# A change to a kernel

A Trainium2 kernel in Tile. Each change is traced through the code before it is run; then its result is given, and at the end why.

## The inputs

From the reference program:

~~~python
D_MODEL = 1024
BATCH = 1
SEQ = 512
DEPTH = 2
N_MIXERS = 2
N_LAYERS_A = (DEPTH + 1) // 2
N_LAYERS_B = DEPTH // 2
A_HEADS = 4
A_QK_DIM = D_MODEL // (2 * A_HEADS)
A_V_DIM = D_MODEL // A_HEADS
A_CHUNK = 128
A_HQ = A_HEADS * A_QK_DIM
A_HV = A_HEADS * A_V_DIM
A_IN_COLS = 2 * A_HQ + 2 * A_HV + 2 * A_HEADS
B_HEADS = 8
B_HEAD_DIM = D_MODEL // (2 * B_HEADS)
B_V_DIM = 2 * B_HEAD_DIM
B_ROT_DIM = B_HEAD_DIM // 4
ROPE_THETA = 500000.0
Q_BLOCK = 128
B_IN_COLS = 3 * D_MODEL
N_EXPERTS = 16
N_GROUPS = 4
EXPERTS_PER_GROUP = N_EXPERTS // N_GROUPS
TOP_K = 2
D_EXPERT = 512
MOE_BLOCK = 128
EPS = 1e-6
kernel_name = "hybrid_mlstm_diffattn_grouped_moe"
_drawn_inputs = setup_inputs
def setup_inputs(seed: int = 0) -> dict:
    key = jax.random.key(seed)
    ks = jax.random.split(key, 24)
    f32 = jnp.float32
    nrm = lambda k, shape, s: jax.random.normal(k, shape, f32) * s
    offs = jax.random.randint(ks[2], (BATCH, 1), 0, 4096, dtype=jnp.int32)
    positions = offs + jnp.arange(SEQ, dtype=jnp.int32)[None, :]
    f_bias = jnp.linspace(3.0, 6.0, A_HEADS, dtype=f32)[None, :] + nrm(ks[8], (N_LAYERS_A, A_HEADS), 0.1)
    i_bias = nrm(ks[9], (N_LAYERS_A, A_HEADS), 0.1)
    return {
        "x": nrm(ks[0], (BATCH, SEQ, D_MODEL), 1.0),
        "c": nrm(ks[1], (BATCH, D_MODEL), 1.0),
        "positions": positions,
        "norm1": 1.0 + nrm(ks[3], (DEPTH, D_MODEL), 0.02),
        "norm2": 1.0 + nrm(ks[4], (DEPTH, D_MODEL), 0.02),
        "w_ada": nrm(ks[5], (DEPTH, D_MODEL, 6 * D_MODEL), 0.5 * D_MODEL ** -0.5),
        "b_ada": nrm(ks[6], (DEPTH, 6 * D_MODEL), 0.02),
        "a_w_in": nrm(ks[7], (N_LAYERS_A, D_MODEL, A_IN_COLS), D_MODEL ** -0.5),
        "a_b_if": jnp.concatenate([i_bias, f_bias], axis=-1),
        "a_h_norm": 1.0 + nrm(ks[10], (N_LAYERS_A, A_HV), 0.02),
        "a_w_out": nrm(ks[11], (N_LAYERS_A, A_HV, D_MODEL), A_HV ** -0.5),
        "b_w_in": nrm(ks[12], (N_LAYERS_B, D_MODEL, B_IN_COLS), D_MODEL ** -0.5),
        "b_q_norm": 1.0 + nrm(ks[13], (N_LAYERS_B, B_HEAD_DIM), 0.02),
        "b_k_norm": 1.0 + nrm(ks[14], (N_LAYERS_B, B_HEAD_DIM), 0.02),
        "b_lam_q1": nrm(ks[15], (N_LAYERS_B, B_HEAD_DIM), 0.1),
        "b_lam_k1": nrm(ks[16], (N_LAYERS_B, B_HEAD_DIM), 0.1),
        "b_lam_q2": nrm(ks[17], (N_LAYERS_B, B_HEAD_DIM), 0.1),
        "b_lam_k2": nrm(ks[18], (N_LAYERS_B, B_HEAD_DIM), 0.1),
        "b_o_norm": 1.0 + nrm(ks[19], (N_LAYERS_B, B_V_DIM), 0.02),
        "b_w_out": nrm(ks[20], (N_LAYERS_B, D_MODEL, D_MODEL), D_MODEL ** -0.5),
        "w_router": nrm(ks[21], (D_MODEL, N_EXPERTS), D_MODEL ** -0.5),
        "router_bias": nrm(ks[22], (N_EXPERTS,), 0.01),
        "moe_w_gu": nrm(ks[23], (DEPTH, N_EXPERTS, D_MODEL, 2 * D_EXPERT), D_MODEL ** -0.5),
        "moe_w_down": nrm(jax.random.fold_in(key, 99), (DEPTH, N_EXPERTS, D_EXPERT, D_MODEL), D_EXPERT ** -0.5),
    }
def setup_inputs(seed=0):
    import zlib
    import numpy as np
    out = dict(_drawn_inputs(seed))
    spreads = {}
    factors = {'norm1': 2.78,
     'a_h_norm': 3.254,
     'b_q_norm': 8.0,
     'b_k_norm': 8.0,
     'b_lam_q1': 2.977,
     'b_lam_k1': 3.399,
     'b_lam_q2': 3.238,
     'b_lam_k2': 4.015,
     'b_o_norm': 5.079}
    for name, (base, spread) in spreads.items():
        noise = np.random.default_rng([zlib.crc32(name.encode()), seed]).standard_normal(out[name].shape)
        drawn = base * np.exp(spread * noise) if base else spread * noise
        out[name] = __import__('jax').numpy.asarray(drawn.astype(out[name].dtype))
    for name, factor in factors.items():
        out[name] = (out[name] * factor).astype(out[name].dtype)
    return out
~~~

## The kernel

This version passes the check below. Parts that the changes do not touch are left out, as marked.

~~~python
import math
from contextlib import ExitStack
from itertools import chain
import numpy as np
import concourse.bass as bass
import concourse.tile as tile
from concourse import mybir
from concourse.bass import ds
from concourse._compat import with_exitstack
F32 = mybir.dt.float32
F32R = mybir.dt.float32r
BF16 = mybir.dt.bfloat16
I32 = mybir.dt.int32
AF = mybir.ActivationFunctionType
ALU = mybir.AluOpType
AX = mybir.AxisListType
PSUM = bass.MemoryType.PSUM
DRAM = bass.MemoryType.DRAM
P = 128
S = 512
D = 1024
NT = S // P
NK = D // P
EPS = 1e-6
NEG = -1e30
AH = 4
ADV = 256
AQK = 512
BH = 8
BHD = 64
ROPE_HALF = 8
ROPE_THETA = 500000.0
NE = 16
EPG = 4
DE = 512
OOB = 1 << 20
N_RAW = 3
N_RAW2 = 7
N_RAW3 = 3
MAGIC = 12582912.0
# ... lines 41 to 44 left out
def trunk(ctx, tc, x, c, positions, norm1, norm2, w_ada, b_ada, a_w_in, a_b_if, a_h_norm, a_w_out,
# ... lines 46 to 48 left out
    V, A, T, G, SP = nc.vector, nc.scalar, nc.tensor, nc.gpsimd, nc.sync
    const = ctx.enter_context(tc.tile_pool(name="const", bufs=1))
    raws = ctx.enter_context(tc.tile_pool(name="raws", bufs=N_RAW))
    wsp = ctx.enter_context(tc.tile_pool(name="wsp", bufs=3))
    small = ctx.enter_context(tc.tile_pool(name="small", bufs=2))
    dram = ctx.enter_context(tc.tile_pool(name="dram", bufs=1, space=DRAM))
    ps_mm = ctx.enter_context(tc.tile_pool(name="ps_mm", bufs=4, space=PSUM))
    ps_y = ctx.enter_context(tc.tile_pool(name="ps_y", bufs=2, space=PSUM))
    ps_t = ctx.enter_context(tc.tile_pool(name="ps_t", bufs=2, space=PSUM))
    def mm_tile(name):
        return ps_mm.tile([P, 512], F32, tag="mm", name=name)
    def y_tile(name):
        return ps_y.tile([P, 512], F32, tag="y", name=name)
    def t_tile(name):
        return ps_t.tile([P, 512], F32, tag="t", name=name)
    queue = []
    clock = [0, 0]
    def later(delay, fn):
        clock[1] += 1
        queue.append((clock[0] + delay * 1.5, clock[1], fn))
    def run_first():
        first = min(queue, key=lambda q: q[:2])
        queue.remove(first)
        first[2]()
    def step(most=2):
        clock[0] += 1
        for _ in range(most):
            if queue and min(q[0] for q in queue) <= clock[0]:
                run_first()
    def drain():
        while queue:
            clock[0] = max(clock[0], min(q[0] for q in queue))
            run_first()
    live = {}
    def take(what, most):
        while live.get(what, 0) >= most:
            run_first()
        live[what] = live.get(what, 0) + 1
    def give(what):
        live[what] -= 1
    xt = []
    for t in range(NT):
        x_t = const.tile([P, D], F32, name=f"x{t}")
        SP.dma_start(x_t, x[0, t * P:(t + 1) * P, :])
        xt.append(x_t)
    jp = const.tile([P, P], F32, name="jp")
    G.iota(jp, pattern=[[1, P]], base=0, channel_multiplier=-1, allow_small_or_imprecise_dtypes=True)
    ident = const.tile([P, P], F32, name="ident")
    V.tensor_scalar(ident, jp, 0.0, None, op0=ALU.is_equal)
    before = const.tile([P, P], BF16, name="before")
    V.tensor_scalar(before, jp, 0.0, None, op0=ALU.is_gt)
    maskT = const.tile([P, P], F32, name="maskT")
    V.tensor_scalar(maskT, jp, 0.0, NEG, op0=ALU.is_lt, op1=ALU.mult)
    maskW = const.tile([P, S], F32, name="maskW")
    V.memset(maskW[:, 0:S - P], 0.0)
    V.tensor_scalar(maskW[:, S - P:], jp, 0.0, NEG, op0=ALU.is_gt, op1=ALU.mult)
    ones_b = const.tile([P, P], BF16, name="ones_b")
    V.memset(ones_b, 1.0)
    ones_f = const.tile([P, P], F32, name="ones_f")
    V.memset(ones_f, 1.0)
    nhalf = const.tile([P, 16], F32, name="nhalf")
    V.memset(nhalf, -0.5)
    upto_f = const.tile([P, P], F32, name="upto_f")
    V.tensor_scalar(upto_f, jp, 0.0, None, op0=ALU.is_ge)
    with tc.tile_pool(name="start", bufs=1) as start:
        vrow = start.tile([P, P], F32, name="vrow")
# ... lines 115 to 117 left out
        vrow2 = start.tile([16, P], F32, name="vrow2")
        A.dma_start(vrow2, norm2.rearrange("l (r p) -> (l r) p", p=P))
        pv = t_tile("pv")
        T.transpose(pv[:, 0:120], vrow[0:120, :], ident[0:120, 0:120])
        T.transpose(pv[:, 128:144], vrow2, ident[0:16, 0:16])
    vcol = const.tile([P, 144], F32, name="vcol")
# ... lines 124 to 128 left out
    cact = const.tile([P, NK], F32, name="cact")
    A.activation(cact, vcol[:, 96:104], AF.Silu)
    wrt = const.tile([P, NK, NE], F32, name="wrt")
    rbias = const.tile([P, NE], F32, name="rbias")
    eidx = const.tile([P, 2, NE], F32, name="eidx")
    left = const.tile([P, EPG, EPG], F32, name="left")
    jidx = const.tile([1, 8, NE], F32, name="jidx")
    val = const.tile([P, NT, 2, 2], I32, name="val")
    marks = const.tile([P, NT, 2, 3], F32, name="marks")
    slot = const.tile([P, P], F32, name="slot")
    lists, h2ds, yds = [], [], []
    for l in range(2):
        lists.append(dram.tile([S * NE, 2], I32, name=f"list{l}"))
        h2ds.append(dram.tile([S, D], F32, name=f"h2d{l}"))
        yds.append(dram.tile([2 * S, D], F32, name=f"yd{l}"))
    def moe_constants():
        fill = room[0].tile([P, P], I32, name="fill")
        G.memset(fill, OOB)
        G.dma_start(wrt, w_router.rearrange("(k p) e -> p k e", p=P))
        G.dma_start(rbias, router_bias.rearrange("(o e) -> o e", o=1).to_broadcast([P, NE]))
        G.iota(eidx, pattern=[[0, 2], [1, NE]], base=0, channel_multiplier=0, allow_small_or_imprecise_dtypes=True)
        G.iota(left, pattern=[[1, EPG], [-1, EPG]], base=0, channel_multiplier=0, allow_small_or_imprecise_dtypes=True)
        V.tensor_scalar(left, left, 0.0, None, op0=ALU.is_gt)
        G.iota(jidx, pattern=[[1, 8], [0, NE]], base=0, channel_multiplier=0, allow_small_or_imprecise_dtypes=True)
        G.iota(val[:, :, :, 0], pattern=[[2 * P, NT], [1, 2]], base=0, channel_multiplier=2)
        G.iota(val[:, :, :, 1], pattern=[[P, NT], [0, 2]], base=0, channel_multiplier=1)
        small_ints = dict(allow_small_or_imprecise_dtypes=True)
        G.iota(marks[:, :, :, 0], pattern=[[1, NT], [0, 2]], base=1, channel_multiplier=0, **small_ints)
        G.iota(marks[:, :, :, 1], pattern=[[0, NT], [1, 2]], base=0, channel_multiplier=2, **small_ints)
        G.iota(marks[:, :, :, 2], pattern=[[0, NT], [0, 2]], base=0, channel_multiplier=1, **small_ints)
        G.iota(slot, pattern=[[1, P]], base=0, channel_multiplier=0, **small_ints)
        for l in range(2):
            G.dma_start(lists[l].rearrange("(p f) two -> p (f two)", p=P), fill)
    def load(src, a, n, name, where=None):
        pool, tag, bufs = where or (raws, "raw", N_RAW)
        raw = pool.tile([P, a, n], F32, tag=tag, name=name, bufs=bufs)
        SP.dma_start(raw, src)
        return raw
    def split(raw, a, n, name):
        hi = wsp.tile([P, a, n], F32R, tag="whi", name=name + "h")
        lo = wsp.tile([P, a, n], F32R, tag="wlo", name=name + "l")
        A.activation(hi, raw, AF.Copy)
        V.tensor_tensor(lo, raw, hi.bitcast(F32), op=ALU.subtract)
        return hi, lo
    def triple(p0, p1, xh, xl, hi, lo, first, last):
        hi, lo = hi.rearrange("p o n -> p (o n)"), lo.rearrange("p o n -> p (o n)")
        T.matmul(p0, xh, hi[:, 0:512], start=first, stop=False)
        T.matmul(p1, xh, hi[:, 512:], start=first, stop=False)
        T.matmul(p0, xh, lo[:, 0:512], start=False, stop=False)
        T.matmul(p1, xh, lo[:, 512:], start=False, stop=False)
        T.matmul(p0, xl, hi[:, 0:512], start=False, stop=last)
        T.matmul(p1, xl, hi[:, 512:], start=False, stop=last)
    wk = lambda w: w.rearrange("(k p) n -> p k n", p=P)
    room = [None, 2, []]
    mod = const.tile([P, 2, 6, NK], F32, name="mod")
    def ada(l, j):
        if room[2]:
            room[2].pop()()
        acc = room[0].tile([P, D], F32, tag="acc", name=f"acc{l}{j}", bufs=room[1])
        for ch in range(4):
# ... lines 189 to 200 left out
    def ada_sums(l, j, acc):
        ps = t_tile(f"psada{l}{j}")
        for k in range(NK):
            T.matmul(ps[:, k:k + 1], acc[:, k * P:(k + 1) * P], ones_f[:, 0:1], start=True, stop=True)
        V.tensor_tensor(mod[:, l, j], ps[:, 0:NK], badc[:, l, j], op=ALU.add)
    def ada_half(l, hf, where):
        accs = []
        for i, j in enumerate((1, 0)):
            acc = room[0].tile([P, D], F32, tag="acc", name=f"acc{l}{j}{hf}", bufs=2)
# ... lines 210 to 221 left out
        def sums():
            ps = t_tile(f"psada{l}{hf}")
            for i in range(2):
                for k in range(4):
                    T.matmul(ps[:, (1 - i) * 4 + k:(1 - i) * 4 + k + 1], accs[i][:, k * P:(k + 1) * P],
                             ones_f[:, 0:1], start=True, stop=True)
            c4 = slice(hf * 4, hf * 4 + 4)
            V.tensor_tensor(mod[:, l, 0:2, c4], ps[:, 0:8].rearrange("p (j k) -> p j k", j=2), badc[:, l, 0:2, c4],
                            op=ALU.add)
        return sums
    def modulation_parts(l):
        for i, j in (((0, 2), (0, 3), (0, 4), (0, 5), (1, 0), (1, 1)), ((1, 2), (1, 3), (1, 4), (1, 5)))[l]:
            yield from ada(i, j)
    def modscale(l, j, nrm, name):
        a = small.tile([P, NK], F32, tag="modscale", name=name, bufs=4)
        V.tensor_scalar(a, mod[:, l, j], 1.0, None, op0=ALU.add)
        V.tensor_tensor(a, a, nrm, op=ALU.mult)
        return a
    def rowbcast(dst, col):
        for hf in range(2):
            ps = t_tile("psrow")
            for k in range(4):
                T.transpose(ps[:, k * P:(k + 1) * P], col[:, hf * 4 + k:hf * 4 + k + 1].to_broadcast([P, P]), ident)
            A.activation(dst[:, hf * 512:(hf + 1) * 512], ps, AF.Copy)
    def rstd_of(src, ncol, count, name):
        r = small.tile([P, ncol], F32, tag=f"rstd{ncol}", name=name, bufs=4)
        V.tensor_scalar(r, src, 1.0 / count, EPS, op0=ALU.mult, op1=ALU.add)
        G.tensor_tensor(r, r, nhalf[:, 0:ncol], op=ALU.pow)
        return r
    def normed(t, xn, name, on=V):
        ss = small.tile([P, 1], F32, tag="ss", name="ss" + name, bufs=4)
        A.activation(xn, xt[t], AF.Square, accum_out=ss)
        r = rstd_of(ss, 1, D, "r" + name)
        if on is A:
            A.activation(xn, xt[t], AF.Copy, scale=r)
        else:
            on.tensor_scalar(xn, xt[t], r, None, op0=ALU.mult)
        return xn
    def normed_T(l, pool):
        xn4 = pool.tile([P, NT, D + 4], F32, tag="xn", name=f"xn4{l}")
        xT = pool.tile([P, NK, S], F32, tag="xnT", name=f"xnT{l}")
# ... lines 263 to 275 left out
    def modulated(l, xT, hhi, hlo, kts=range(NK)):
        k0, k1 = kts[0], kts[-1] + 1
        a1 = small.tile([P, NK], F32, tag="modscale", name=f"a1_{l}{k0}", bufs=4)
        V.tensor_scalar(a1[:, k0:k1], mod[:, l, 1, k0:k1], 1.0, None, op0=ALU.add)
        V.tensor_tensor(a1[:, k0:k1], a1[:, k0:k1], n1c[:, l, k0:k1], op=ALU.mult)
        sh = mod[:, l, 0]
        for kt in kts:
            V.tensor_scalar(xT[:, kt], xT[:, kt], a1[:, kt:kt + 1], sh[:, kt:kt + 1], op0=ALU.mult, op1=ALU.add)
            A.activation(hhi[:, kt], xT[:, kt], AF.Copy)
            V.tensor_tensor(hlo[:, kt], xT[:, kt], hhi[:, kt].bitcast(F32), op=ALU.subtract)
    def rows_to_T(row, t, dhi, dlo, name):
        for hf in range(2):
            ps = t_tile(f"{name}{hf}")
            for k in range(4):
                kt = hf * 4 + k
                T.transpose(ps[:, k * P:(k + 1) * P], row[:, kt * P:(kt + 1) * P], ident)
            pv3 = ps.rearrange("p (k t) -> p k t", k=4)
            dh = dhi[:, hf * 4:hf * 4 + 4, t * P:(t + 1) * P]
            A.activation(dh, pv3, AF.Copy)
            V.tensor_tensor(dlo[:, hf * 4:hf * 4 + 4, t * P:(t + 1) * P], pv3, dh.bitcast(F32), op=ALU.subtract)
    def strip(w, col0, name, mix, n=512):
        a = 1024 // n
        for k0 in range(0, NK, 2 * a):
            raw = load(wk(w[k0 * P:(k0 + 2 * a) * P, col0:col0 + n]), 2 * a, n, f"{name}w{k0}")
            for k in (0, a):
                yield k0 + k, split(raw[:, k:k + a], a, n, f"{name}s{k0 + k}")
                next(mix, None)
    def proj_rows(hhi, hlo, w, col0, evac, name, mix, n=512):
        ps = [mm_tile(f"{name}p{t}")[:, 0:n] for t in range(NT)]
        for kt0, (hi, lo) in strip(w, col0, name, mix, n):
# ... lines 306 to 317 left out
        ps = [mm_tile(f"{name}p{h}") for h in range(4)]
        for kt0, (hi, lo) in strip(w, col0, name, mix):
# ... lines 320 to 329 left out
    def residual(t, n0, ps, grow):
        tmp = small.tile([P, 512], F32, tag="restmp", name="restmp", bufs=1)
        V.tensor_tensor(tmp, ps, grow[:, n0:n0 + 512], op=ALU.mult)
        V.tensor_tensor(xt[t][:, n0:n0 + 512], xt[t][:, n0:n0 + 512], tmp, op=ALU.add)
    def out_proj(l, half, grow, hi, lo, w_out, mods, done):
        ts = (2 * half, 2 * half + 1)
        ps = {(t, n): mm_tile(f"po{l}{t}{n}") for t in ts for n in range(2)}
        parts = {}
        def products(t, kt):
            triple(ps[t, 0], ps[t, 1], hi[:, kt, t * P:(t + 1) * P], lo[:, kt, t * P:(t + 1) * P],
                   *parts[kt], kt == 0, kt == NK - 1)
            if kt == NK - 1:
                for n in range(2):
                    residual(t, n * 512, ps[t, n], grow)
                done(t)
            step()
        for ch in range(4):
# ... lines 347 to 358 left out
    def mlstm(outer, mods):
        w_in = a_w_in[0]
        hhi = outer.tile([P, NK, S], F32R, tag="hhi", name="hhi")
        hlo = outer.tile([P, NK, S], F32R, tag="hlo", name="hlo")
        with ExitStack() as st:
            pool = st.enter_context(tc.tile_pool(name="mls", bufs=1))
# ... lines 365 to 368 left out
            def second_half():
                sums = ada_half(0, 1, ((pool, "h8", 2), (pool, "h8", 2), None, None))
                yield
                sums()
                modulated(0, xT, hhi, hlo, range(4, 8))
                yield
            wg_raw = pool.tile([P, NK, 2 * AH], F32, name="wg_raw")
            G.dma_start(wg_raw, wk(w_in[:, 3072:3080]))
            bif = pool.tile([P, 2 * AH], F32, name="bif")
            G.dma_start(bif, a_b_if[0:1, :].to_broadcast([P, 2 * AH]))
            hn = pool.tile([P, D], F32, name="hn")
            G.dma_start(hn, a_h_norm[0:1, :].to_broadcast([P, D]))
            later(12, moe_constants)
            gt = lambda name: pool.tile([P, NT, AH], F32, name=name)
            NCH = NT * AH
            av, wv, ie, dec, enm, nm, b, bl = (gt(n) for n in ("av", "wv", "ie", "dec", "enm", "nm", "b", "bl"))
            as4 = lambda ps, o: ps[:, o:o + NCH].rearrange("p (t h) -> p t h", t=NT)
            def gates_split():
                wg = pool.tile([P, NK, 4 * AH], F32R, name="wg")
                G.tensor_copy(wg[:, :, 0:8], wg_raw)
                G.tensor_tensor(wg[:, :, 8:16], wg_raw, wg[:, :, 0:8].bitcast(F32), op=ALU.subtract)
                later(8, lambda: gates_logits(wg))
            def gates_logits(wg):
                psg = t_tile("psg")
                for kt in range(NK):
                    T.matmul(psg[0:16], wg[:, kt], hhi[:, kt], start=kt == 0, stop=False)
                    T.matmul(psg[0:16], wg[:, kt], hlo[:, kt], start=False, stop=kt == NK - 1)
                gT = pool.tile([16, S], F32, name="gT")
                A.activation(gT, psg[0:16], AF.Copy)
                later(2, lambda: gates_turn(gT))
            def gates_turn(gT):
# ... lines 400 to 403 left out
                ga = pool.tile([P, NT, 2 * AH], F32, name="ga")
# ... lines 405 to 418 left out
            def gates_sums(ig, lf):
                psb = t_tile("psb")
                lf2 = lf.rearrange("p t h -> p (t h)")
                T.matmul(psb[:, 0:NCH], upto_f, lf2, start=True, stop=True)
                T.matmul(psb[:, NCH:2 * NCH], ones_f, lf2, start=True, stop=True)
                V.tensor_copy(b, as4(psb, 0))
                V.tensor_copy(bl, as4(psb, NCH))
                V.tensor_tensor(av, ig, b, op=ALU.subtract)
                later(3, gates_rows)
            def gates_rows():
                psa = t_tile("psa")
                T.transpose(psa[0:NCH, 0:P], av.rearrange("p t h -> p (t h)"), ident)
                ar = pool.tile([NCH, P], F32, name="ar")
                cm = pool.tile([NCH, P], F32, name="cm")
                V.tensor_copy(ar, psa[0:NCH, 0:P])
                V.tensor_tensor_scan(cm, ar, ar, NEG, op0=ALU.max, op1=ALU.max)
                later(3, lambda: gates_cols(cm))
            def gates_cols(cm):
# ... lines 437 to 440 left out
                mp = pool.tile([P, NT + 1, AH], F32, name="mp")
# ... lines 442 to 457 left out
            qT = pool.tile([P, AH, S], F32, tag="qT", name="qT")
            kT = pool.tile([P, AH, S], F32, tag="kT", name="kT")
# ... lines 460 to 465 left out
            va = pool.tile([P, NT, AH, ADV + 1], F32, tag="xn", name="va")
            V.memset(va[:, :, :, ADV:ADV + 1], 1.0)
            hrows = [pool.tile([P, 2, D], F32, tag="h8", name=f"hrow{q}", bufs=2) for q in range(2)]
            hrow = lambda t: hrows[t // 2][:, t % 2]
            core = pool.tile([P, NK, S], F32, tag="xnT", name="core").rearrange("p k s -> p (k s)")
            W = 2 * (ADV + 1)
# ... lines 472 to 476 left out
            def prep(g, i):
# ... lines 478 to 483 left out
                dT = pool.tile([P, 2, P], F32, tag="dT", name=f"dT{g}{i}", bufs=2)
                V.tensor_tensor(dT, ps[:, 0:2 * P].rearrange("p (h t) -> p h t", h=2),
                                maskT[:, None, :].to_broadcast([P, 2, P]), op=ALU.add)
                if i:
                    qis[g, i] = pool.tile([P, 2, P], F32, tag="qi", name=f"qi{g}{i}", bufs=2)
# ... lines 489 to 495 left out
                sTs[g, i] = pool.tile([P, 2, P], F32, tag="sT", name=f"sT{g}{i}", bufs=3)
                V.tensor_tensor(sTs[g, i], py[:, 0:2 * P].rearrange("p (h t) -> p h t", h=2), dT, op=ALU.mult)
            def kprep(g, i):
                take("kws", 2)
                kw[g, i] = kws[len(kw) % 2]
                ps = t_tile(f"k{g}{i}")
                for n in range(2):
                    T.transpose(ps[:, n * P:(n + 1) * P], kT[:, 2 * g + n, cs[i]], ident)
                for n in range(2):
                    V.tensor_scalar(kw[g, i][:, n], ps[:, n * P:(n + 1) * P], wv[:, i, 2 * g + n:2 * g + n + 1], None,
                                    op0=ALU.mult)
            def numer(g, i):
# ... lines 508 to 515 left out
                r = pool.tile([P, 2], F32, tag="r2", name=f"r2{g}{i}", bufs=2)
# ... lines 517 to 520 left out
                ss = pool.tile([P, 2], F32, tag="ss2", name=f"ss2{g}{i}", bufs=2)
                for n in range(2):
                    junk = pool.tile([P, ADV], BF16, tag="jk", name=f"jk{i}{n}", bufs=1)
# ... lines 524 to 528 left out
                gate(g, i)
            def gate(g, i):
                ready[g, i] = ready.get((g, i), 0) + 1
                if ready[g, i] == 2:
                    hr = hrow(i)[:, g * 512:(g + 1) * 512].rearrange("p (h d) -> p h d", h=2)
                    V.tensor_tensor(hr, hr, nums[i][:, :, 0:ADV], op=ALU.mult)
            def update(g, i):
                give("kws")
                for n in range(2):
                    h = 2 * g + n
                    pn = y_tile(f"c{i}{h}")
                    T.matmul(pn[:, 0:ADV + 1], kw[g, i][:, n], va[:, i, h], start=True, stop=True)
                    if i == 0:
                        V.tensor_copy(cst[:, h], pn[:, 0:ADV + 1])
                    else:
                        V.scalar_tensor_tensor(cst[:, h], cst[:, h], dec[:, i, h:h + 1], pn[:, 0:ADV + 1],
                                               op0=ALU.mult, op1=ALU.add)
            def pair(g):
                for i in range(NT):
                    later(1 + 4 * i, lambda i=i: prep(g, i))
                    later(5 + 4 * i, lambda i=i: numer(g, i))
                    if i < NT - 1:
                        later(2 + 4 * i, lambda i=i: kprep(g, i))
                        later(6 + 4 * i, lambda i=i: update(g, i))
            def evac_v(t, ps, s):
                A.activation(va[:, t, 2 * s:2 * s + 2, 0:ADV], ps.rearrange("p (h d) -> p h d", h=2), AF.Copy)
            def evac_o(t, ps, s):
                hr = hrow(t)[:, s * 512:(s + 1) * 512]
                A.activation(hr, ps, AF.Sigmoid)
                V.tensor_tensor(hr, hr, hn[:, s * 512:(s + 1) * 512], op=ALU.mult)
                gate(s, t)
# ... lines 560 to 569 left out
            h2hi = outer.tile([P, NK, S], F32R, tag="hhi", name="h2hi")
            h2lo = outer.tile([P, NK, S], F32R, tag="hlo", name="h2lo")
# ... lines 572 to 578 left out
    def rope_tables(pool):
        pos_i = pool.tile([P, NT], I32, name="pos_i")
        G.dma_start(pos_i, positions[0, :].rearrange("(t p) -> p t", p=P))
        pos = pool.tile([P, NT], F32, name="pos")
        V.tensor_copy(pos, pos_i)
        freq = pool.tile([P, ROPE_HALF], F32, name="freq")
# ... lines 585 to 587 left out
        ang, n, r, q = (pool.tile(shape, F32, name=nm) for nm in ("ang", "nturn", "rem", "quad"))
# ... lines 589 to 601 left out
    def attention(outer, mods):
# ... lines 603 to 605 left out
        hhi = outer.tile([P, NK, S], F32R, tag="hhi", name="hhi1")
        hlo = outer.tile([P, NK, S], F32R, tag="hlo", name="hlo1")
        with ExitStack() as st:
            pool = st.enter_context(tc.tile_pool(name="att", bufs=1))
# ... lines 610 to 612 left out
            lamv = pool.tile([P, 4, BHD], F32, name="lamv")
            for i, v in enumerate((b_lam_q1, b_lam_k1, b_lam_q2, b_lam_k2)):
                G.dma_start(lamv[:, i], v[0:1, :].to_broadcast([P, BHD]))
            lam2 = pool.tile([P, 2], F32, name="lam2")
            nlam = pool.tile([P, 1], F32, name="nlam")
# ... lines 618 to 623 left out
            onr = pool.tile([P, 1], F32, name="onr")
# ... lines 625 to 627 left out
            for nm, w in (("q", b_q_norm), ("k", b_k_norm)):
                wr = pool.tile([P, R2], F32, name=f"wr{nm}")
                G.dma_start(wr, w[0:1, 0:R2].to_broadcast([P, R2]))
                wc = pool.tile([P, 1], F32, name=f"wc{nm}")
# ... lines 632 to 634 left out
                tab = pool.tile([P, NT, 2 * R2], F32, name=f"tab{nm}")
# ... lines 636 to 643 left out
            qT = pool.tile([P, BH, S], F32, tag="xnT", name="qTb")
            kT = pool.tile([P, BH, S], F32, name="kTb")
            v = pool.tile([P, NT, D + 4], F32, tag="xn", name="vb")
            orow = [pool.tile([P, BH, P], F32, name=f"orow{j}") for j in range(NT)]
            oss = pool.tile([P, NT, BH], F32, name="oss")
            pending = [BH] * NT
            def evac_qk(t, ps, dst, tab, wc, h0, nh):
                ng, n = 2 * nh, nh * P
                take("qrow", 4)
                row = pool.tile([P, 512], F32, tag="qrow", name="qrow", bufs=4)[:, 0:n]
                sq = pool.tile([P, 512], F32, tag="p1", name="qsq", bufs=3)[:, 0:n]
                ss = pool.tile([P, 8], F32, tag="qss", name="qss", bufs=3)[:, 0:ng]
# ... lines 656 to 661 left out
                rot = pool.tile([P, 8, R2], F32, tag="rot", name="rot", bufs=2)[:, 0:ng]
# ... lines 663 to 667 left out
                def turn():
                    give("qrow")
                    pt = t_tile("qkT")[:, 0:n]
                    for h in range(nh):
                        T.transpose(pt[:, h * P:(h + 1) * P], row[:, h * P:(h + 1) * P], ident)
                    A.activation(dst[:, h0:h0 + nh, t * P:(t + 1) * P], pt.rearrange("p (h t) -> p h t", h=nh),
                                 AF.Copy, scale=wc)
                later(6, turn)
            def scores(j, h):
# ... lines 677 to 680 left out
                mx = pool.tile([P, 6], F32, tag="mx", name=f"mx{j}{h}", bufs=4)
                for cc in range(2):
# ... lines 683 to 686 left out
                    p = pool.tile([P, S], F32, tag=f"p{cc}", name=f"p{j}{h}{cc}", bufs=3)
# ... lines 688 to 699 left out
            def probs_T(j, h, p0, mx):
                take("aT", 2)
                give("p0")
                n = (j + 1) * P
                pt = t_tile(f"aT{j}{h}")
                for kb in range(j + 1):
                    T.transpose(pt[:, kb * P:(kb + 1) * P], p0[:, kb * P:(kb + 1) * P], ident)
                aT = pool.tile([P, S], F32, tag="aT", name=f"aTs{j}{h}", bufs=2)
                A.activation(aT[:, 0:n], pt[:, 0:n], AF.Copy)
                later(2, lambda: values(j, h, aT, mx))
            def values(j, h, aT, mx):
# ... lines 711 to 717 left out
                junk = pool.tile([P, P], BF16, tag="ojk", name="ojk")
# ... lines 719 to 722 left out
            def heads(js, hs, gap):
                for n, (j, h) in enumerate((j, h) for j in js for h in hs):
                    later(1 + gap * n, lambda j=j, h=h: scores(j, h))
# ... lines 726 to 734 left out
            ohi = outer.tile([P, NK, S], F32R, tag="hhi", name="ohi")
            olo = outer.tile([P, NK, S], F32R, tag="hlo", name="olo")
            def heads_to_T(j):
                r = rstd_of(oss[:, j], BH, P, f"ors{j}")
                V.tensor_tensor(orow[j], orow[j], r[:, :, None].to_broadcast([P, BH, P]), op=ALU.mult)
                later(3, lambda: heads_turn(j))
            def heads_turn(j):
                for hf in range(2):
# ... lines 743 to 747 left out
                    o32 = pool.tile([P, S], F32, tag="aT", name="o32", bufs=2)
# ... lines 749 to 759 left out
    def ranks(pool, dst, v, n):
        shape = [P, n, EPG, EPG]
        other, own = v[:, :, None, :].to_broadcast(shape), v[:, :, :, None].to_broadcast(shape)
        gt, eq = (pool.tile(shape, F32, tag=f"{nm}{n}", name=nm, bufs=1) for nm in ("gt", "eq"))
        V.tensor_tensor(eq, other, own, op=ALU.is_equal)
        V.tensor_tensor(gt, other, own, op=ALU.is_gt)
        V.tensor_tensor(eq, eq, left[:, None].to_broadcast(shape), op=ALU.mult)
        V.tensor_tensor(gt, gt, eq, op=ALU.add)
        V.tensor_reduce(dst, gt, axis=AX.X, op=ALU.add)
    def route(l, ahead, pool, h2d, lst_d):
        arow, srow = (pool.tile([P, D], F32, name=n) for n in ("arow", "srow"))
        rowbcast(arow, modscale(l, 4, n2c[:, l], f"a2_{l}"))
        rowbcast(srow, mod[:, l, 3])
        gw = ahead.tile([P, 2, NT], F32, name="gw")
        lst = ahead.tile([P, NE, 2], I32, name="lst")
        count = ahead.tile([1, NE], F32, name="count")
        eid = ahead.tile([P, 2, NT], F32, name="eid")
        pk = ahead.tile([P, 2, NT], F32, name="pk")
        ohb = pool.tile([P, NT, NE], BF16, name="ohb")
        xgs = [ahead.tile([P, D], F32, name=f"xg{i}") for i in range(2)]
        psr, psl = {}, []
        g4 = lambda v: v.rearrange("p t (g e) -> p (t g) e", e=EPG)
        def tile_done(t):
            h2 = pool.tile([P, D], F32, name=f"h2{t}") if t < 2 else xgs[t - 2]
            normed(t, h2, f"e{l}{t}", A)
            on = G if t < 2 else V
            on.tensor_tensor(h2, h2, arow, op=ALU.mult)
            on.tensor_tensor(h2, h2, srow, op=ALU.add)
            later(2, lambda: turn(t, h2))
        def turn(t, h2):
            h2T = pool.tile([P, NK, P], F32, tag="h2T", name=f"h2T{t}", bufs=2)
# ... lines 791 to 801 left out
        def logits(t, h2T):
            if t % 2 == 0:
                psr[t // 2] = y_tile(f"psr{t}")
            o = psr[t // 2][:, (t % 2) * NE:(t % 2 + 1) * NE]
            for kt in range(NK):
                T.matmul(o, h2T[:, kt], wrt[:, kt], start=kt == 0, stop=kt == NK - 1)
            if t % 2:
                choose(t // 2)
        def choose(q):
            r3 = lambda n: pool.tile([P, 2, NE], F32, tag=n, name=n, bufs=2)
# ... lines 812 to 816 left out
            gs = pool.tile([P, 2, 4], F32, tag="gs", name="gs", bufs=2)
            grk = pool.tile([P, 2, 4], F32, tag="grk", name="grk", bufs=2)
# ... lines 819 to 826 left out
        def place(q, sc, ohs, tmp):
# ... lines 828 to 840 left out
            for k, oh in enumerate(ohs):
                told = pool.tile([P, 2, 3, NE], BF16, tag="told", name="told", bufs=2)
# ... lines 843 to 846 left out
                for n in range(2):
                    hot = pool.tile([P, P], BF16, tag="hot", name="hot", bufs=4)
# ... lines 849 to 854 left out
            rt = pool.tile([P, 2], F32, tag="rt", name="rt", bufs=2)
# ... lines 856 to 865 left out
        def fill_list(ps):
            ls = pool.tile([P, 3, NE], F32, name="ls")
            le = pool.tile([P, NE], F32, name="le")
            lf = pool.tile([P, NE, 2], F32, name="lf")
            V.tensor_copy(ls, ps[:, 0:3 * NE].rearrange("p (c e) -> p c e", c=3))
            V.tensor_scalar(le, ls[:, 0], 0.0, float(OOB), op0=ALU.is_equal, op1=ALU.mult)
            for i, n in enumerate((2 * P, P)):
                V.scalar_tensor_tensor(lf[:, :, i], ls[:, 0], float(n), ls[:, 1 + i], op0=ALU.mult, op1=ALU.add)
                V.scalar_tensor_tensor(lf[:, :, i], lf[:, :, i], float(-n), le, op0=ALU.add, op1=ALU.add)
            V.tensor_copy(lst, lf)
        def fill_lists():
            dst_f = ahead.tile([P, 2, NT], F32, name="dst_f")
            dst = ahead.tile([P, 2, NT], I32, name="dst")
            V.scalar_tensor_tensor(dst_f, pk, float(NE), eid, op0=ALU.mult, op1=ALU.add)
            V.tensor_copy(dst, dst_f)
            scat = []
            for t in range(NT):
                for k in range(2):
                    si = G.indirect_dma_start(
                        out=lst_d[:, :], out_offset=bass.IndirectOffsetOnAxis(ap=dst[:, k, t:t + 1], axis=0),
                        in_=val[:, t, k], in_offset=None)
                    for o in scat:
                        tc.declare_no_dep(si.ins, o.ins, reason="each assignment has a slot of its own")
                    scat.append(si)
        return tile_done, xgs, gw, lst, count, fill_lists
    def overflow_blocks(pool, count):
        nb = pool.tile([1, NE], F32, name="nb")
        cum = pool.tile([1, NE], F32, name="cum")
        gt = pool.tile([1, NE], F32, name="gt")
        V.tensor_scalar(nb, count, float(P), None, op0=ALU.is_gt)
        for q in (2, 3):
            V.tensor_scalar(gt, count, float(q * P), None, op0=ALU.is_gt)
            V.tensor_tensor(nb, nb, gt, op=ALU.add)
        V.tensor_tensor_scan(cum, ones_f[0:1, 0:NE], nb, 0.0, op0=ALU.mult, op1=ALU.add)
        le = pool.tile([1, 8, NE], F32, name="le")
        V.tensor_tensor(le, cum[:, None, :].to_broadcast([1, 8, NE]), jidx, op=ALU.is_le)
        eb = pool.tile([1, 2, 8], F32, name="eb")
        V.tensor_reduce(eb[:, 0], le, axis=AX.X, op=ALU.add)
        V.tensor_tensor(le, le, nb[:, None, :].to_broadcast([1, 8, NE]), op=ALU.mult)
        V.tensor_reduce(eb[:, 1], le, axis=AX.X, op=ALU.add)
        V.scalar_tensor_tensor(eb[:, 1], eb[:, 1], -1.0, jidx[:, :, 0], op0=ALU.mult, op1=ALU.add)
        V.tensor_scalar(eb[:, 1], eb[:, 1], 1.0, None, op0=ALU.add)
        ebi = pool.tile([1, 17], I32, name="ebi")
        V.tensor_copy(ebi[:, 0:16], eb.rearrange("p a b -> p (a b)"))
        V.tensor_copy(ebi[:, 16:17], cum[:, NE - 1:NE])
        return ebi
    def moe(l, pool, ahead, far, grow, xgs, gw, lst, count, fill_lists):
        h2d, yd, lst_d = h2ds[l], yds[l], lists[l]
        turn = [0]
        def where():
            i = turn[0] % (N_RAW + N_RAW2 + N_RAW3)
            turn[0] += 1
            return None if i in (1, 4, 7) else (far, "raw3", N_RAW3) if i >= N_RAW + N_RAW2 else (ahead, "raw2", N_RAW2)
        def gather_T(itok, xg, nm):
            G.indirect_dma_start(out=xg, out_offset=None, in_=h2d[:, :],
                                 in_offset=bass.IndirectOffsetOnAxis(ap=itok, axis=0),
                                 bounds_check=S - 1, oob_is_err=False)
            xhi = pool.tile([P, NK, P], F32R, tag="xhi", name="xhi" + nm, bufs=2)
            xlo = pool.tile([P, NK, P], F32R, tag="xlo", name="xlo" + nm, bufs=2)
            rows_to_T(xg, 0, xhi, xlo, "xT" + nm)
            return xhi, xlo, mm_tile("pg" + nm), mm_tile("pu" + nm)
        def gate_up(state, gu, chunks, nm):
            xhi, xlo, pg, pu = state
            for ch in chunks:
                raw = load(gu(ch), 2, D, f"gu{nm}{ch}", where())
                for k in range(2):
                    kt = ch * 2 + k
                    hi, lo = split(raw[:, k:k + 1], 1, D, f"gus{nm}{kt}")
                    triple(pg, pu, xhi[:, kt], xlo[:, kt], hi, lo, kt == 0, kt == NK - 1)
        def activate(state, nm):
            _, _, pg, pu = state
            act = pool.tile([P, DE], F32, tag="act", name="act" + nm, bufs=2)
            A.activation(act, pg, AF.Silu)
            V.tensor_tensor(act, act, pu, op=ALU.mult)
            return act
        def act_T(act, nm):
            ahi = pool.tile([P, 4, P], F32R, tag="ahi", name="ahi" + nm, bufs=2)
            alo = pool.tile([P, 4, P], F32R, tag="alo", name="alo" + nm, bufs=2)
            ps = t_tile("aT" + nm)
            for k in range(4):
                T.transpose(ps[:, k * P:(k + 1) * P], act[:, k * P:(k + 1) * P], ident)
            pv3 = ps.rearrange("p (k t) -> p k t", k=4)
            A.activation(ahi, pv3, AF.Copy)
            V.tensor_tensor(alo, pv3, ahi.bitcast(F32), op=ALU.subtract)
            return ahi, alo
        def project_down(ahi, alo, down, irow, nm):
            py = [y_tile("py0" + nm), y_tile("py1" + nm)]
            for ch in range(2):
                raw = load(down(ch), 2, D, f"dn{nm}{ch}", where())
                for k in range(2):
                    kt = ch * 2 + k
                    hi, lo = split(raw[:, k:k + 1], 1, D, f"dns{nm}{kt}")
                    triple(py[0], py[1], ahi[:, kt], alo[:, kt], hi, lo, kt == 0, kt == 3)
            yo = pool.tile([P, D], F32, tag="yo", name="yo" + nm, bufs=2)
            for n in range(2):
                A.activation(yo[:, n * 512:(n + 1) * 512], py[n], AF.Copy)
            G.tensor_tensor(yo, yo, grow, op=ALU.mult)
            return G.indirect_dma_start(out=yd[:, :], out_offset=bass.IndirectOffsetOnAxis(ap=irow, axis=0),
                                        in_=yo, in_offset=None, bounds_check=2 * S - 1, oob_is_err=False)
        def gu_of(e):
            return lambda ch: wk(moe_w_gu[l, e, ch * 256:(ch + 1) * 256, :])
        def down_of(e):
            return lambda ch: wk(moe_w_down[l, e, ch * 256:(ch + 1) * 256, :])
        scat = []
        cur = gather_T(lst[:, 0, 1:2], xgs[0], "e0")
        gate_up(cur, gu_of(0), (0, 1), "e0")
        for e in range(NE):
            nxt = gather_T(lst[:, e + 1, 1:2], xgs[(e + 1) % 2], f"e{e + 1}") if e + 1 < NE else None
            gate_up(cur, gu_of(e), (2, 3), f"e{e}")
            act = activate(cur, f"e{e}")
            if nxt:
                gate_up(nxt, gu_of(e + 1), (0,), f"e{e + 1}")
            aT = act_T(act, f"e{e}")
            if nxt:
                gate_up(nxt, gu_of(e + 1), (1,), f"e{e + 1}")
            si = project_down(*aT, down_of(e), lst[:, e, 0:1], f"e{e}")
            for o in scat:
                tc.declare_no_dep(si.ins, o.ins, reason="each assignment has a row of its own")
            scat.append(si)
            cur = nxt
            if e == 0:
                fill_lists()
                ebi = overflow_blocks(pool, count)
        nblk = nc.values_load(ebi[0:1, 16:17], min_val=0, max_val=7)
        lov = pool.tile([P, 2], I32, name="lov")
        blk = lst_d.rearrange("(b s e) two -> b s e two", b=NT, e=NE)
        with tc.For_i(0, nblk, 1) as j:
            er = SP.value_load(ebi[0:1, ds(j, 1)], min_val=0, max_val=NE - 1)
            br = SP.value_load(ebi[0:1, ds(j + 8, 1)], min_val=1, max_val=NT - 1)
            SP.dma_start(lov, blk[ds(br, 1), :, ds(er, 1), :].rearrange("b s e two -> (b s e) two"))
            cur = gather_T(lov[:, 1:2], xgs[0], "o")
            gate_up(cur, lambda ch: wk(moe_w_gu[l, ds(er, 1), ch * 256:(ch + 1) * 256, :].rearrange(
                "o k n -> (o k) n")), (0, 1, 2, 3), "o")
            project_down(*act_T(activate(cur, "o"), "o"),
                         lambda ch: wk(moe_w_down[l, ds(er, 1), ch * 256:(ch + 1) * 256, :].rearrange(
                             "o k n -> (o k) n")), lov[:, 0:1], "o")
        for t in range(NT):
            yk = raws.tile([P, 2, D], F32, tag="raw", name=f"yk{t}")
            SP.dma_start(yk, yd[t * 2 * P:(t + 1) * 2 * P, :].rearrange("(p k) d -> p k d", k=2))
            for k in range(2):
                A.activation(yk[:, k], yk[:, k], AF.Copy, scale=gw[:, k, t:t + 1])
                V.tensor_tensor(xt[t], xt[t], yk[:, k], op=ALU.add)
            if l == 1:
                SP.dma_start(out[0, t * P:(t + 1) * P, :], xt[t])
    def dump():
        for t in range(NT):
            SP.dma_start(out[0, t * P:(t + 1) * P, :], xt[t])
    def layer(l, w_out, st):
        with tc.tile_pool(name=f"outer{l}", bufs=1, side="right") as outer:
            grow = lambda: outer.tile([P, D], F32, tag="grow", name=f"grow{l}")
            mods = modulation_parts(l)
            mixer = (mlstm, attention)[l](outer, mods)
            hi, lo = next(mixer)
            g1 = grow()
            rowbcast(g1, mod[:, l, 2])
            todo = []
            out_proj(l, 0, g1, hi, lo, w_out, mods, todo.append)
            for _ in chain(mods, mixer):
                pass
            while room[2]:
                room[2].pop()()
            ahead = st.enter_context(tc.tile_pool(name=f"ahead{l}", bufs=1))
            gm = ahead.tile([P, D], F32, name="growm")
            rowbcast(gm, mod[:, l, 5])
            with tc.tile_pool(name=f"rt{l}", bufs=1, side="right") as pool:
# ... lines 1031 to 1035 left out
        if upto > 2 * l + 1:
            pool = st.enter_context(tc.tile_pool(name=f"moe{l}", bufs=1))
            far = st.enter_context(tc.tile_pool(name=f"far{l}", bufs=1, side="right"))
# ... lines 1039 to 1046 left out
_INS = ['x', 'c', 'positions', 'norm1', 'norm2', 'w_ada', 'b_ada', 'a_w_in', 'a_b_if', 'a_h_norm', 'a_w_out',
        'b_w_in', 'b_q_norm', 'b_k_norm', 'b_lam_q1', 'b_lam_k1', 'b_lam_q2', 'b_lam_k2', 'b_o_norm', 'b_w_out',
        'w_router', 'router_bias', 'moe_w_gu', 'moe_w_down']
_OUTS = [((1, 512, 1024), 'float32')]
def kernel(**inputs):
# ... lines 1052 to 1055 left out
    for name in _INS:
        a = np.ascontiguousarray(inputs[name])
        arrays[f"in_{name}_dram"] = a
        args.append(nc.dram_tensor(f"in_{name}_dram", a.shape, mybir.dt.from_np(a.dtype), kind="ExternalInput").ap())
    for i, (shape, dtype) in enumerate(_OUTS):
        dt = mybir.dt.from_np(np.dtype(dtype))
        args.append(nc.dram_tensor(f"out_{i}_dram", shape, dt, kind="ExternalOutput").ap())
# ... lines 1063 to 1068 left out
~~~

## The check

Each version is built for the chip and then run in the instruction-level simulator with its race detector on. The run must end, and the outputs must be finite and agree with the reference within bounds. A version can fail by a data race, a semaphore race, a deadlock, NaN or inf, wrong values, a read of memory that it has not written, or a refusal by the build. The simulator fills memory that was never written with NaN and refuses most reads of bytes that still belong to an earlier tile. Tile gives a tile its slot at its first write; tiles of one tag take their slots in the order in which the code first writes them, while other ready work may be reordered; a deadlock over slots is found when the kernel is built. The race detector takes semaphore waits and drains, with what follows from them, as order. Queue order serves between TensorE's matmuls and transposes, except in the row-tile case below; on another engine it does not order a compute instruction's write after an earlier compute instruction's read, whatever the distance. It also counts as data races, when nothing orders them, two engines on one PSUM bank and 32-partition quadrant, reads included; two matmuls from different row tiles of one tiling mode into one bank and quadrant; and two Pool instructions in which different Q7 cores both read or both write the same 16 partitions, the cores being counted from each operand's start partition. A wait on an engine's compute instruction covers its earlier compute instructions. Most reads of SBUF or PSUM bytes last written under another tensor's name are refused, padding included.

## Change 1, to the kernel above

~~~diff
--- before.py
+++ after.py
@@ -136,11 +136,12 @@
     val = const.tile([P, NT, 2, 2], I32, name="val")
     marks = const.tile([P, NT, 2, 3], F32, name="marks")
     slot = const.tile([P, P], F32, name="slot")
-    lists, h2ds, yds = [], [], []
+    lists, h2ds, yds, gwds = [], [], [], []
     for l in range(2):
         lists.append(dram.tile([S * NE, 2], I32, name=f"list{l}"))
         h2ds.append(dram.tile([S, D], F32, name=f"h2d{l}"))
         yds.append(dram.tile([2 * S, D], F32, name=f"yd{l}"))
+        gwds.append(dram.tile([2 * S, 1], F32, name=f"gwd{l}"))
     def moe_constants():
         fill = room[0].tile([P, P], I32, name="fill")
         G.memset(fill, OOB)
@@ -910,7 +911,7 @@
         V.tensor_copy(ebi[:, 16:17], cum[:, NE - 1:NE])
         return ebi
     def moe(l, pool, ahead, far, grow, xgs, gw, lst, count, fill_lists):
-        h2d, yd, lst_d = h2ds[l], yds[l], lists[l]
+        h2d, yd, gwd, lst_d = h2ds[l], yds[l], gwds[l], lists[l]
         turn = [0]
         def where():
             i = turn[0] % (N_RAW + N_RAW2 + N_RAW3)
@@ -948,7 +949,7 @@
             A.activation(ahi, pv3, AF.Copy)
             V.tensor_tensor(alo, pv3, ahi.bitcast(F32), op=ALU.subtract)
             return ahi, alo
-        def project_down(ahi, alo, down, irow, nm):
+        def project_down(ahi, alo, down, nm):
             py = [y_tile("py0" + nm), y_tile("py1" + nm)]
             for ch in range(2):
                 raw = load(down(ch), 2, D, f"dn{nm}{ch}", where())
@@ -956,17 +957,72 @@
                     kt = ch * 2 + k
                     hi, lo = split(raw[:, k:k + 1], 1, D, f"dns{nm}{kt}")
                     triple(py[0], py[1], ahi[:, kt], alo[:, kt], hi, lo, kt == 0, kt == 3)
-            yo = pool.tile([P, D], F32, tag="yo", name="yo" + nm, bufs=2)
+            return py
+        def yo_tile(nm):
+            return pool.tile([P, D], F32, tag="yo", name="yo" + nm, bufs=2)
+        def scatter(yo, irow):
+            si = G.indirect_dma_start(out=yd[:, :], out_offset=bass.IndirectOffsetOnAxis(ap=irow, axis=0),
+                                      in_=yo, in_offset=None, bounds_check=2 * S - 1, oob_is_err=False)
+            for o in scattered:
+                tc.declare_no_dep(si.ins, o.ins, reason="each assignment has a row of its own")
+            return si
+        def prepare(rows, nm):
+            zero = yo_tile("z" + nm)
+            G.memset(zero, 0.0)
+            si = scatter(zero, rows[:, 0:1])
+            gate = pool.tile([P, 1], F32, tag="gate", name="gate" + nm, bufs=2)
+            G.memset(gate, 0.0)
+            G.indirect_dma_start(out=gate, out_offset=None, in_=gwd[:, :],
+                                 in_offset=bass.IndirectOffsetOnAxis(ap=rows[:, 0:1], axis=0),
+                                 bounds_check=2 * S - 1, oob_is_err=False)
+            tok = pool.tile([P, 1], F32, tag="tok", name="tok" + nm, bufs=2)
+            V.tensor_copy(tok, rows[:, 1:2])
+            sel = pool.tile([P, NT, P], F32R, tag="sel", name="sel" + nm, bufs=1)
+            for t in range(NT):
+                V.tensor_scalar(sel[:, t], slot, float(t * P), tok, op0=ALU.add, op1=ALU.is_equal)
+            return si, gate, sel
+        def add_to_tokens(py, gate, sel, nm):
+            yo = yo_tile(nm)
             for n in range(2):
-                A.activation(yo[:, n * 512:(n + 1) * 512], py[n], AF.Copy)
-            G.tensor_tensor(yo, yo, grow, op=ALU.mult)
-            return G.indirect_dma_start(out=yd[:, :], out_offset=bass.IndirectOffsetOnAxis(ap=irow, axis=0),
-                                        in_=yo, in_offset=None, bounds_check=2 * S - 1, oob_is_err=False)
+                V.scalar_tensor_tensor(yo[:, n * 512:(n + 1) * 512], py[n], gate, grow[:, n * 512:(n + 1) * 512],
+                                       op0=ALU.mult, op1=ALU.mult)
+            hi, lo = split(yo[:, None, :], 1, D, "yos" + nm)
+            for t in range(NT):
+                for n in range(2):
+                    cols = slice(n * 512, (n + 1) * 512)
+                    ps = mm_tile(f"pc{nm}{t}{n}")
+                    T.matmul(ps, sel[:, t], hi[:, 0, cols], start=True, stop=False)
+                    T.matmul(ps, sel[:, t], lo[:, 0, cols], start=False, stop=True)
+                    V.tensor_tensor(xt[t][:, cols], xt[t][:, cols], ps, op=ALU.add)
         def gu_of(e):
             return lambda ch: wk(moe_w_gu[l, e, ch * 256:(ch + 1) * 256, :])
         def down_of(e):
             return lambda ch: wk(moe_w_down[l, e, ch * 256:(ch + 1) * 256, :])
-        scat = []
+        def overflow():
+            ebi = overflow_blocks(pool, count)
+            nblk = nc.values_load(ebi[0:1, 16:17], min_val=0, max_val=7)
+            lov = pool.tile([P, 2], I32, name="lov")
+            blk = lst_d.rearrange("(b s e) two -> b s e two", b=NT, e=NE)
+            with tc.For_i(0, nblk, 1) as j:
+                er = SP.value_load(ebi[0:1, ds(j, 1)], min_val=0, max_val=NE - 1)
+                br = SP.value_load(ebi[0:1, ds(j + 8, 1)], min_val=1, max_val=NT - 1)
+                SP.dma_start(lov, blk[ds(br, 1), :, ds(er, 1), :].rearrange("b s e two -> (b s e) two"))
+                _, gate, sel = prepare(lov, "o")
+                cur = gather_T(lov[:, 1:2], xgs[0], "o")
+                gate_up(cur, lambda ch: wk(moe_w_gu[l, ds(er, 1), ch * 256:(ch + 1) * 256, :].rearrange(
+                    "o k n -> (o k) n")), (0, 1, 2, 3), "o")
+                py = project_down(*act_T(activate(cur, "o"), "o"),
+                                  lambda ch: wk(moe_w_down[l, ds(er, 1), ch * 256:(ch + 1) * 256, :].rearrange(
+                                      "o k n -> (o k) n")), "o")
+                add_to_tokens(py, gate, sel, "o")
+        def combine():
+            for t in range(NT):
+                yk = raws.tile([P, 2, D], F32, tag="raw", name=f"yk{t}")
+                SP.dma_start(yk, yd[t * 2 * P:(t + 1) * 2 * P, :].rearrange("(p k) d -> p k d", k=2))
+                for k in range(2):
+                    A.activation(yk[:, k], yk[:, k], AF.Copy, scale=gw[:, k, t:t + 1])
+                    V.tensor_tensor(xt[t], xt[t], yk[:, k], op=ALU.add)
+        scattered = []
         cur = gather_T(lst[:, 0, 1:2], xgs[0], "e0")
         gate_up(cur, gu_of(0), (0, 1), "e0")
         for e in range(NE):
@@ -978,34 +1034,27 @@
             aT = act_T(act, f"e{e}")
             if nxt:
                 gate_up(nxt, gu_of(e + 1), (1,), f"e{e + 1}")
-            si = project_down(*aT, down_of(e), lst[:, e, 0:1], f"e{e}")
-            for o in scat:
-                tc.declare_no_dep(si.ins, o.ins, reason="each assignment has a row of its own")
-            scat.append(si)
+            py = project_down(*aT, down_of(e), f"e{e}")
+            if nxt:
+                yo = yo_tile(f"e{e}")
+                for n in range(2):
+                    A.activation(yo[:, n * 512:(n + 1) * 512], py[n], AF.Copy)
+                G.tensor_tensor(yo, yo, grow, op=ALU.mult)
+                scattered.append(scatter(yo, lst[:, e, 0:1]))
+            else:
+                add_to_tokens(py, gate, sel, f"e{e}")
             cur = nxt
             if e == 0:
+                G.dma_start(gwd.rearrange("(t p k) o -> p k (t o)", t=NT, k=2), gw)
                 fill_lists()
-                ebi = overflow_blocks(pool, count)
-        nblk = nc.values_load(ebi[0:1, 16:17], min_val=0, max_val=7)
-        lov = pool.tile([P, 2], I32, name="lov")
-        blk = lst_d.rearrange("(b s e) two -> b s e two", b=NT, e=NE)
-        with tc.For_i(0, nblk, 1) as j:
-            er = SP.value_load(ebi[0:1, ds(j, 1)], min_val=0, max_val=NE - 1)
-            br = SP.value_load(ebi[0:1, ds(j + 8, 1)], min_val=1, max_val=NT - 1)
-            SP.dma_start(lov, blk[ds(br, 1), :, ds(er, 1), :].rearrange("b s e two -> (b s e) two"))
-            cur = gather_T(lov[:, 1:2], xgs[0], "o")
-            gate_up(cur, lambda ch: wk(moe_w_gu[l, ds(er, 1), ch * 256:(ch + 1) * 256, :].rearrange(
-                "o k n -> (o k) n")), (0, 1, 2, 3), "o")
-            project_down(*act_T(activate(cur, "o"), "o"),
-                         lambda ch: wk(moe_w_down[l, ds(er, 1), ch * 256:(ch + 1) * 256, :].rearrange(
-                             "o k n -> (o k) n")), lov[:, 0:1], "o")
-        for t in range(NT):
-            yk = raws.tile([P, 2, D], F32, tag="raw", name=f"yk{t}")
-            SP.dma_start(yk, yd[t * 2 * P:(t + 1) * 2 * P, :].rearrange("(p k) d -> p k d", k=2))
-            for k in range(2):
-                A.activation(yk[:, k], yk[:, k], AF.Copy, scale=gw[:, k, t:t + 1])
-                V.tensor_tensor(xt[t], xt[t], yk[:, k], op=ALU.add)
-            if l == 1:
+            if e == 1:
+                si, gate, sel = prepare(lst[:, NE - 1], f"e{NE - 1}")
+                scattered.append(si)
+                overflow()
+            if e == NE - 2:
+                combine()
+        if l == 1:
+            for t in range(NT):
                 SP.dma_start(out[0, t * P:(t + 1) * P, :], xt[t])
     def dump():
         for t in range(NT):
~~~

### Trace

1. The diff, hunk by hunk.
 - Constants: `gwds` adds two DRAM tiles `[2 * S, 1]` F32.
 - `moe` header: binds `gwd`.
 - `project_down`: drops `irow`, and now returns the two `y` PSUM tiles.
 - New helpers: `yo_tile` (tag `yo`, bufs 2), `scatter`, `prepare` (tags `gate` bufs 2, `tok` bufs 2, `sel` bufs 1) and `add_to_tokens` (tags `yo`, `whi`/`wlo`, PSUM tag `mm`, and `xt`).
 - `overflow()`: wraps the old `For_i`, adding `prepare(lov, "o")` and `add_to_tokens`. `combine()` wraps the old final sum.
 - Expert loop: experts 0 to 14 scatter as before and expert 15 uses `add_to_tokens`. `prepare` for expert 15 and `overflow()` run at e = 1, and `combine()` at e = 14. Output stores follow the loop.

2. `gwd` layout. Row t*256 + p*2 + k receives `gw[p, k, t]` through `gwd.rearrange("(t p k) o -> p k (t o)", t=NT, k=2)`. The row numbers in `val[..., 0]` have base 0, channel step 2, t step 2P = 256 and k step 1, giving the same t*256 + 2p + k. All 1024 rows are written at e = 0, and the gather in `prepare` comes at e = 1 under the same DRAM tile, so a tracked dependence orders it. Shapes and rows agree.

3. Does an empty slot leave NaN in `gate`? `G.memset(gate, 0.0)` fills every partition before the gather, and an index of OOB exceeds `bounds_check=2 * S - 1` with `oob_is_err=False`, so those rows stay 0. The gather writes after the memset on a tracked tile. Closed.

4. Does `sel` choose the right token? `slot` is an iota 0..127 along the free axis, the same on every partition. For t = 0 the test is c + 0 == tok; for t = 3 it is c + 384 == tok. `tok` is the integer token converted to F32, exact below 2^24. An empty slot has a token near 1 << 20, equal to none of 0..511, so its row of `sel` is all zero. `T.matmul(ps, sel[:, t], hi...)` forms sel.T @ yo, so row c of the result is the sum over slots whose token is t*128 + c. Values hold. `sel` is F32R written by VectorE, and `hi`/`lo` are F32R from `split`, so both operands have one dtype. PSUM output is 512 F32, one bank.

5. Do `yd` rows of expert 15 and of overflow blocks hold anything when `combine()` reads them at e = 14? `prepare` scatters `zero` to exactly `rows[:, 0:1]`, for `lst[:, 15]` and for each `lov`. Experts 0 to 14 scatter the other rows, the last one just before `combine()`. `declare_no_dep` applies only among scatters of distinct rows; the read of `yd` still follows each. Closed.

6. Does the loop disturb expert 2, whose `cur` is open at that moment? At e = 1, `nxt` was gathered into `xgs[0]` and its `pge2`, `pue2` hold two of four `mm` slots. The loop's gather rewrites `xgs[0]` after the transposes of expert 2 have read it, a tracked order. `xhi`/`xlo` have bufs 2: e2 and o. `pgo`, `puo` take the other two `mm` slots, and are released by `activate`; the eight `pco` tiles then rotate through those two. No starvation there.

7. Tags used by both calls of `prepare`, slot by slot. First call at e = 1: `gatee15`, `toke15`, `sele15`. Second call, inside `overflow()`: `gateo`, `toko`, `selo`. `gate` has bufs 2, so e15 and o coexist. `tok` has bufs 2, and `toke15` is finished after the four compares. `yo` has bufs 2; `ze15` is released by its scatter, and `zo` likewise.

8. `sel` is declared `tag="sel", name="sel" + nm, bufs=1`: one slot of NT*P*4 = 2048 bytes per partition. `sele15` takes it at its first write, the first `V.tensor_scalar(sel[:, t], ...)` at e = 1. Who reads `sele15` last? The matmuls in `add_to_tokens(py, gate, sel, f"e{e}")`, reached only where `nxt` is None, at e = 15. `sel` in the outer loop is that tile; inside `overflow()` the name `sel` is local, so it is not replaced.

9. Is the slot free when `selo` is first written? The loop body, traced at e = 1, writes `selo` for t = 0. This requires the release of `sele15`, which depends on all its accessors, the sixteen matmuls at e = 15 included.

10. Could those matmuls be moved ahead of the loop? They read `hi` and `lo` split from `yoe15`, which comes from `py0e15`, which needs `activate` of expert 15, which needs `pge15` and `pue15`. These have tag `mm`, and the code writes the eight `pco` tiles of the loop earlier under that tag; tiles of one tag are first written in code order. `pco00` is first written by `T.matmul(ps, sel[:, t], hi[:, 0, cols], ...)`, which reads `selo`. So `selo` waits for `sele15`, whose last reader waits for `pge15`, which follows `pco00`, which waits for `selo`. The `For_i` body is also a block with a barrier at its back edge, placed before expert 15. The cycle holds whatever the number of trips, since the body is scheduled even if `nblk` is 0 at run time.

11. Could the single slot be shared legally because the two have equal shape? No: they are separate `pool.tile` calls, so `selo` is a new tile of the tag and not the same one. Nothing in the code ends `sele15` early.

12. Remaining places. In `add_to_tokens`, `V.scalar_tensor_tensor` takes one PSUM tensor `py[n]`, an SBUF `grow` and a pointer scalar `gate`; the Trainium skill forbids two PSUM tensor inputs for VectorE, and here there is one. Adds into `xt` come one after another on VectorE and are ordered by tracked dependences. `route` is partly left out; `gw` is read at e = 0 in place of the end, and a tracked write precedes it. No second fault shows.

13. Weighing. Values, rows and PSUM slots close in steps 2 to 6. The one-slot tag `sel` in steps 8 to 10 makes a cycle on every schedule, and it is met while slots are assigned, before any run. The forecast is a deadlock over the slot of `sel`, found by the build.

Verdict before the run: it deadlocks (chance of passing: 4 in 100).

### Result

The version deadlocked.

~~~text
DeadlockException: Deadlock detected!
Tile dne40_3726 (needed by I-3727, InstDMACopy from kernel.py::166) is waiting for a slot of tag 'raw3' of pool 'far0' (bufs=3); all of that tag's slots are held by dne20_3378, dne21_3400, gue31_3354.
Tile selo_3044 (needed by I-3001, BassTileLoopBlock from kernel.py::1006) is waiting for a slot of tag 'sel' of pool 'moe0' (bufs=1); all of that tag's slots are held by sele15_2961.
If the tiles on a line above must be live at the same time, raise bufs= for their tag or give some of them another tag.
  line 1112, in kernel: with tile.TileContext(nc, schedule_with_timeline_sim=True) as tc:
~~~

## Trying a fix

Steps 8 to 10 found it: sele15_2961 holds the one slot that selo_3044 needs. The raw3 line, dne40_3726, is likely backlog behind the loop. Building sel inside add_to_tokens makes the lifetimes disjoint without more memory; toke15 and toko fit tok's bufs=2.

~~~diff
--- before.py
+++ after.py
@@ -978,9 +978,9 @@
             tok = pool.tile([P, 1], F32, tag="tok", name="tok" + nm, bufs=2)
             V.tensor_copy(tok, rows[:, 1:2])
+            return si, gate, tok
+        def add_to_tokens(py, gate, tok, nm):
             sel = pool.tile([P, NT, P], F32R, tag="sel", name="sel" + nm, bufs=1)
             for t in range(NT):
                 V.tensor_scalar(sel[:, t], slot, float(t * P), tok, op0=ALU.add, op1=ALU.is_equal)
-            return si, gate, sel
-        def add_to_tokens(py, gate, sel, nm):
             yo = yo_tile(nm)
             for n in range(2):
@@ -1008,5 +1008,5 @@
                 br = SP.value_load(ebi[0:1, ds(j + 8, 1)], min_val=1, max_val=NT - 1)
                 SP.dma_start(lov, blk[ds(br, 1), :, ds(er, 1), :].rearrange("b s e two -> (b s e) two"))
-                _, gate, sel = prepare(lov, "o")
+                _, gate, tok = prepare(lov, "o")
                 cur = gather_T(lov[:, 1:2], xgs[0], "o")
                 gate_up(cur, lambda ch: wk(moe_w_gu[l, ds(er, 1), ch * 256:(ch + 1) * 256, :].rearrange(
@@ -1015,5 +1015,5 @@
                                   lambda ch: wk(moe_w_down[l, ds(er, 1), ch * 256:(ch + 1) * 256, :].rearrange(
                                       "o k n -> (o k) n")), "o")
-                add_to_tokens(py, gate, sel, "o")
+                add_to_tokens(py, gate, tok, "o")
         def combine():
             for t in range(NT):
@@ -1043,5 +1043,5 @@
                 scattered.append(scatter(yo, lst[:, e, 0:1]))
             else:
-                add_to_tokens(py, gate, sel, f"e{e}")
+                add_to_tokens(py, gate, tok, f"e{e}")
             cur = nxt
             if e == 0:
@@ -1049,5 +1049,5 @@
                 fill_lists()
             if e == 1:
-                si, gate, sel = prepare(lst[:, NE - 1], f"e{NE - 1}")
+                si, gate, tok = prepare(lst[:, NE - 1], f"e{NE - 1}")
                 scattered.append(si)
                 overflow()
~~~

selo is written and read wholly inside the loop, and sele15 comes after it in code order, so one slot serves both. Across the loop only gatee15 and toke15 stay live, each under a tag with two slots. The space total is unchanged. The remaining risk is a fault that the deadlock hid, in the moved loop, the scatters declared independent, or the selection matmuls; none is apparent. Chance of passing: 77 in 100.

The patched version deadlocked.

~~~text
DeadlockException: Deadlock detected!
Tile dne40_3721 (needed by I-3722, InstDMACopy from kernel.py::166) is waiting for a slot of tag 'raw3' of pool 'far0' (bufs=3); all of that tag's slots are held by dne20_3373, dne21_3395, gue31_3349.
Tile pgo_3058 (needed by I-2996, BassTileLoopBlock from kernel.py::1006) is waiting for a slot of tag 'mm' of pool 'ps_mm' (bufs=4); only 2 of that tag's slots are held (by pge2_2794, pue2_2795), but this control-flow block can't start until as many are free as its body uses.
If the tiles on a line above must be live at the same time, raise bufs= for their tag or give some of them another tag.
  line 1112, in kernel: with tile.TileContext(nc, schedule_with_timeline_sim=True) as tc:
~~~

### A second try, on top of the first

The first cause held: the sel line is gone, and the block now stops on a need that the first message had not listed. pgo_3058 wants tag mm (bufs=4), but pge2_2794 and pue2_2795 stay open across the loop, because gate_up has run only chunks 0 and 1 of expert 2. The body uses pgo, puo and eight pco tiles, hence all four slots, and the block cannot start until four are free; expert 2 finishes only after it. Step 6 missed this: rotation through two slots does not lower what the block asks for. The change set it off by moving overflow() to e = 1. The repair must cap the body's mm use at two. Taking pc tiles from tag y does so: both y slots are free there, and py0o and py1o are read before the products.

~~~diff
--- before.py
+++ after.py
@@ -991,5 +991,5 @@
                 for n in range(2):
                     cols = slice(n * 512, (n + 1) * 512)
-                    ps = mm_tile(f"pc{nm}{t}{n}")
+                    ps = y_tile(f"pc{nm}{t}{n}")
                     T.matmul(ps, sel[:, t], hi[:, 0, cols], start=True, stop=False)
                     T.matmul(ps, sel[:, t], lo[:, 0, cols], start=False, stop=True)
~~~

The body then uses two mm slots, and two are free beside pge2 and pue2. Recounting its other tags: xhi, xlo, gate and tok need one more of two; y, t and yo are released by expert 1 and ze15; the loop's loads take two raw and four raw2. Nothing allocated earlier needs code after the loop. PSUM size is unchanged. A fault seen only in the run may remain, in the early loop or its values. Chance of passing: 77 in 100.

The patched version passed the check.

The pass confirms that both slot waits are gone; the patched version was not run on a chip. The patch cures the fault, but gives up building `sel` early, and expert 15's sums also move from four `mm` slots to two `y` slots, which no run showed necessary. "only gatee15 and toke15 stay live" and "Nothing allocated earlier needs code after the loop" are false: expert 2's `xhi`, `xlo`, `pg` and `pu` stay open too. Moving `overflow()` to e = 1 did not by itself set off the `mm` wait: the old body used two `mm` slots, and the added `pc` tiles raised that to four. Capping that use at two is one repair, not one that must be made: a loop placed where no expert's `pg` and `pu` are open would find all four slots free.

## Why change 1 failed

Two slot rules decide the case.

The first is Tile's, as the check states it: a slot is given at first write, and tiles of one tag are first written in code order. A tile written before the loop and read only after it, by readers that cannot be moved ahead of the loop (step 10), keeps its slot throughout, and a tag with `bufs=1` has none left for the body.

The second is in the second message: a control-flow block cannot start until as many slots of a tag are free as its body uses. Tiles that rotate inside the body do not lower that need to whatever happens to be free outside. What tiles that the body does not use hold open across the block has to be subtracted from `bufs` first.

Before the change both were met. `sel` did not exist, and the `For_i` stood after expert 15, where `cur` was None and no expert's gate and up sums were open. Its body also asked for just two `mm` tiles, having no `pc` products.

On a chip. The build stops while the instructions are being ordered, so no program exists and nothing reaches a chip.

The trace in hindsight. Steps 8 to 10 decided the first fault. The first try's run, with `sel` out of the way, brought up the second.

Step 6 is false in "No starvation there": it lets the eight `pco` tiles rotate through two `mm` slots, but the block asks for all four before it starts, while expert 2 holds two. Step 13 repeats it in saying that the PSUM slots close, and step 12 in "No second fault shows."

Step 12 is also false in "`gw` is read at e = 0 in place of the end": the DMA into `gwd` at e == 0 is an added read, and `combine()` still reads `scale=gw[:, k, t:t + 1]` at e == 14. Its "a tracked write precedes it" rests on left-out lines, as `place` is only partly printed.

The messages do not speak to steps 2 to 5. The patched version keeps the row layout, the memset of `gate`, the compares and the zero scatters, so its pass supports them.

To carry over. When a change moves a loop between the first write and the last read of some tiles, go through every tag that the loop body uses: the slots that the body uses, also where its tiles could rotate through fewer, plus those held open across the loop by tiles that the body does not use, must not exceed the tag's `bufs`. Count the tiles of a software pipeline as well as those built early for a late use.
